# A change to a kernel

A Trainium2 kernel in Tile for eight cores. Each change is traced through the code before it is run; then its result is given, and at the end why.

## The inputs

From the reference program:

~~~python
D_MODEL = 2048
BATCH = 1
SEQ = 512
DEPTH = 1
N_META = 16
D_MIX = D_MODEL
ATTN_WIDTH = D_MIX // 2
MLSTM_WIDTH = D_MIX - ATTN_WIDTH
ATTN_HEAD_DIM = 64
ATTN_HEADS = ATTN_WIDTH // (2 * ATTN_HEAD_DIM)
ATTN_V_DIM = 2 * ATTN_HEAD_DIM
ROPE_THETA = 10000.0
Q_BLOCK = 128
PAD_LEN = Q_BLOCK - N_META
MLSTM_HEADS = 4
MLSTM_V_DIM = MLSTM_WIDTH // MLSTM_HEADS
MLSTM_QK_DIM = MLSTM_V_DIM // 2
MLSTM_CHUNK = 64
CONV_WIDTH = 4
FORGET_BIAS_INIT = 3.0
PEER_HEADS = 8
PEER_N_KEYS = 128
PEER_N_EXPERTS = PEER_N_KEYS * PEER_N_KEYS
PEER_SUB_DIM = 128
PEER_KEY_DIM = 2 * PEER_SUB_DIM
PEER_TOPK = 16
PEER_TOK_BLOCK = 128
EPS = 1e-6
NEG = -1e30
IN_SIZES = (
    ATTN_HEADS * 2 * ATTN_HEAD_DIM,
    ATTN_HEADS * 2 * ATTN_HEAD_DIM,
    ATTN_HEADS * ATTN_V_DIM,
    MLSTM_HEADS * MLSTM_QK_DIM,
    MLSTM_HEADS * MLSTM_QK_DIM,
    MLSTM_HEADS * MLSTM_V_DIM,
    MLSTM_HEADS * MLSTM_V_DIM,
    MLSTM_HEADS,
    MLSTM_HEADS,
)
IN_COLS = sum(IN_SIZES)
def setup_float32(seed: int = 0) -> dict:
    key = jax.random.key(0)
    ks = jax.random.split(key, 18)
    f32 = jnp.float32
    nrm = lambda k, shape, scale: scale * jax.random.normal(k, shape, f32)
    return {
        'x': nrm(ks[0], (BATCH, SEQ, D_MODEL), 1.0),
        'meta_tokens': nrm(ks[1], (N_META, D_MODEL), 1.0),
        'norm_mix_w': 1.0 + nrm(ks[2], (DEPTH, D_MODEL), 0.02),
        'w_in': nrm(ks[3], (DEPTH, D_MODEL, IN_COLS), D_MODEL ** -0.5),
        'attn_lambda_qk': nrm(ks[4], (DEPTH, 4, ATTN_HEAD_DIM), 0.1),
        'attn_subln_w': 1.0 + nrm(ks[5], (DEPTH, ATTN_V_DIM), 0.02),
        'mlstm_conv_w': nrm(ks[6], (DEPTH, CONV_WIDTH, 2 * MLSTM_HEADS * MLSTM_QK_DIM), CONV_WIDTH ** -0.5),
        'mlstm_conv_b': nrm(ks[7], (DEPTH, 2 * MLSTM_HEADS * MLSTM_QK_DIM), 0.02),
        'mlstm_i_b': nrm(ks[8], (DEPTH, MLSTM_HEADS), 0.1),
        'mlstm_f_b': FORGET_BIAS_INIT + nrm(ks[9], (DEPTH, MLSTM_HEADS), 0.5),
        'mlstm_norm_w': 1.0 + nrm(ks[10], (DEPTH, MLSTM_WIDTH), 0.02),
        'w_out': nrm(ks[11], (DEPTH, D_MIX, D_MODEL), D_MIX ** -0.5),
        'norm_ffn_w': 1.0 + nrm(ks[12], (DEPTH, D_MODEL), 0.02),
        'peer_w_q': nrm(ks[13], (DEPTH, D_MODEL, PEER_HEADS * PEER_KEY_DIM), D_MODEL ** -0.5),
        'peer_sub_keys': nrm(ks[14], (DEPTH, PEER_HEADS, 2, PEER_N_KEYS, PEER_SUB_DIM), PEER_SUB_DIM ** -0.5),
        'peer_u': nrm(ks[15], (DEPTH, PEER_N_EXPERTS, D_MODEL), D_MODEL ** -0.5),
        'peer_v': nrm(ks[16], (DEPTH, PEER_N_EXPERTS, D_MODEL), D_MODEL ** -0.5),
        'norm_final_w': 1.0 + nrm(ks[17], (D_MODEL,), 0.02),
    }
def setup_float32(seed=0):
    import zlib
    import numpy as np
    out = dict(_drawn_inputs(seed))
    spreads = {}
    factors = {'norm_mix_w': 2.743,
     'attn_lambda_qk': 8.0,
     'attn_subln_w': 5.126,
     'mlstm_conv_b': 8.0,
     'mlstm_i_b': 64.0,
     'mlstm_norm_w': 8.0,
     'norm_ffn_w': 8.0,
     'peer_w_q': 6.42,
     'peer_sub_keys': 6.43,
     'peer_u': 7.066,
     'peer_v': 6.408,
     'norm_final_w': 8.004}
    for name, (base, spread) in spreads.items():
        noise = np.random.default_rng([zlib.crc32(name.encode()), seed]).standard_normal(out[name].shape)
        drawn = base * np.exp(spread * noise) if base else spread * noise
        out[name] = __import__('jax').numpy.asarray(drawn.astype(out[name].dtype))
    for name, factor in factors.items():
        out[name] = (out[name] * factor).astype(out[name].dtype)
    return out
def setup_inputs():
    return {k: jnp.asarray(v).astype(jnp.bfloat16) for k, v in setup_float32(0).items()}
~~~

## The kernel

This version passes the check below. Parts that the changes do not touch are left out, as marked.

~~~python
import math
import ml_dtypes
import numpy as np
import concourse.bass as bass
import concourse.tile as tile
from concourse import mybir
from concourse.kernels.custom_comms.mesh import (
    tile_mesh_allgather_device,
    tile_mesh_alltoall_device,
    tile_mesh_reducescatter_device,
)
F = mybir.dt.float32
B = mybir.dt.bfloat16
H = mybir.dt.float16
U32 = mybir.dt.uint32
AF = mybir.ActivationFunctionType
ALU = mybir.AluOpType
AX = mybir.AxisListType
RG = [list(range(8))]
EPS = 1e-6
ALL = ("core_a", "core_b", "hbm")
def input_shard_spec():
    return {
        "peer_w_q": (None, None, ALL),
        "peer_sub_keys": (None, ALL, None, None, None),
        "peer_u": (None, ALL, None),
        "peer_v": (None, ALL, None),
        "mlstm_norm_w": (None, ALL),
        "mlstm_i_b": (None, ("core_a", "core_b")),
        "mlstm_f_b": (None, ("core_a", "core_b")),
    }
def _tables():
# ... lines 33 to 36 left out
    rot = np.zeros((128, 128), np.float32)
# ... lines 38 to 46 left out
    lut = np.tile(np.arange(16, dtype=np.float32)[None, :], (16, 1)).reshape(1, 256).repeat(128, 0)
# ... lines 48 to 52 left out
def kernel(tc, ins, outs, dbg=None):
    nc = tc.nc
    te, ve, se, ge, sy = nc.tensor, nc.vector, nc.scalar, nc.gpsimd, nc.sync
    ftab, iot = _tables()
    d_f = nc.inline_tensor(ftab, name="c_ftab")
    d_iot = nc.inline_tensor(iot, name="c_iot")
    x1d = nc.dram_tensor("x1d", [64, 2048], H)
    pid = nc.partition_id()
    hd = pid // 2
    AO, BO, CO = 0, 65536, 131072
    NB = {"z": 3, "tp": 2, "at": 3}
    with (
        tc.tile_pool(name="big", bufs=1) as big,
        tc.tile_pool(name="ps", bufs=1, space=bass.MemoryType.PSUM) as psp,
    ):
        cnt = [0]
        def sb(name, shape, dt, off):
            cnt[0] += 1
            return big.tile(list(shape), dt, name=name, offset=off, tag=f"{name}_{cnt[0]}")
        def ps(kind, dt=F):
            n = 512 if dt == F else 1024
            cnt[0] += 1
            return psp.tile([128, n], dt, name=f"ps{cnt[0]}", tag=kind, bufs=NB[kind])
        alt = [0]
        def acc():
            alt[0] += 1
            return ps("z" if alt[0] % 2 else "at")
        cur = [0]
        def bump(name, shape, dt):
            n = int(np.prod(shape[1:])) * mybir.dt.size(dt)
            n = (n + 31) // 32 * 32
            t = sb(name, shape, dt, cur[0])
            cur[0] += n
            return t
        def rsqrt(dst, src, scale):
            se.activation(dst, src, AF.Sqrt, bias=epsT[0:dst.shape[0]], scale=scale)
            ve.reciprocal(dst, dst)
        C2 = CO + 12288
        TOP = 212800
        PERS = TOP - 4608
        cur[0] = PERS
        identF = bump("identF", [128, 128], F)
        identB = bump("identB", [128, 128], B)
        identH = bump("identH", [128, 128], H)
        blk = bump("blk", [128, 128], F)
        onesF = bump("onesF", [128, 128], F)
        onesB = bump("onesB", [128, 128], B)
        vT = bump("vT", [128, 48], F)
# ... lines 101 to 105 left out
        assert cur[0] <= TOP, cur[0] - TOP
        def tiny(name, n, dt=F):
            return bump(name, [128, n], dt)
        winQ = sb("winQ", [128, 16, 256], B, AO)
        xlo = sb("xlo", [128, 16, 528], H, AO + 8192)
        winM = sb("winM", [128, 16, 256], B, AO + 25088)
        winG = sb("winG", [128, 16, 2], B, AO + 33280)
        xhi = sb("xhi", [128, 16, 528], H, AO + 33344)
        winN = sb("winN", [128, 16, 384], B, AO + 50240)
        diag = [sb(f"dg{i}", [128, 4, 128], H, AO + 62528 + 1024 * i) for i in range(2)]
        lamt = sb("lamt", [128, 256], B, AO + 64576)
        xnp = [sb(f"xn{p}", [128, 4, 512], B, BO + 4096 * p) for p in range(4)]
        xm = sb("xm", [16, 2048], B, BO + 16384)
        vecA = sb("vecA", [16, 128], B, BO + 20480)
        vec = sb("vec", [48, 128], B, BO + 20736)
        ftmp = sb("ftmp", [128, 128], F, BO + 21248)
        xmt = sb("xmt", [128, 16, 16], F, BO + 21760)
        cur[0] = C2
        rsbc = bump("rsbc", [128, 528], F)
        rcos = bump("rcos", [128, 528], F)
        rsin = bump("rsin", [128, 528], F)
        rotm = bump("rotm", [128, 128], F)
        zr = [bump(f"zr{i}", [128, 528], F) for i in range(2)]
        ra = bump("ra", [128, 528], F)
        cmT = bump("cmT", [128, 128], F)
        mpre = [bump(f"mpre{i}", [128, 532], H) for i in range(2)]
        qr = bump("qr", [128, 528], F)
        kr = bump("kr", [128, 528], F)
        Z2 = bump("Z2", [2, 528], F)
        rcy0 = sb("rcy0", [128, 528], F, AO + 22592)
        rcy1 = ra
        rowS = bump("rowS", [1, 528], F)
        rowM = sb("rowM", [1, 528], F, C2 + 4224)
        rowI = sb("rowI", [1, 528], F, AO + 20480)
        rowC = sb("rowC", [1, 528], F, C2 + 2112)
        vmhi = bump("vmhi", [128, 5, 258], H)
        vmlo = bump("vmlo", [128, 5, 256], H)
        osig = bump("osig", [128, 4, 128], F)
        subw = bump("subw", [128, 128], F)
        subB = bump("subB", [128, 128], B)
        mnw = bump("mnw", [128, 128], B)
        m16 = [bump(f"m16{i}", [128, 528], H) for i in range(2)]
        Pt = [bump(f"P{i}", [128, 2, 528], H) for i in range(2)]
        At = [bump(f"A{i}", [128, 528], H) for i in range(4)]
        ATt = [bump(f"AT{i}", [128, 5, 128], H) for i in range(2)]
        Wt = [bump(f"W{i}", [128, 512], F) for i in range(2)]
        dgm = bump("dgm", [128, 4, 128], F)
        SW = bump("SW", [128, 5, 512], H)
        mix = bump("mix", [128, 4, 260], F)
        junk = bump("junk", [128, 512], B)
        gb = bump("gb", [1, 4], F)
        gbB = bump("gbB", [1, 4], B)
        ssqp = bump("ssqp", [128, 5, 4], F)
        rs5 = tiny("rs5", 8)
        nrs = tiny("nrs", 8)
        ccol = tiny("ccol", 8)
        emt = tiny("emt", 4)
        lam = tiny("lam", 4)
# ... lines 164 to 170 left out
        x3 = x2.rearrange("(t p) d -> p t d", p=128)
        w2 = ins["w_in"][0].rearrange("(k p) c -> p k c", p=128)
        cw = ins["mlstm_conv_w"][0]
        se.dma_start(identF[:], d_f[:, 1184:1312])
        se.dma_start(vecA[:], ins["norm_mix_w"][0].rearrange("(k p) -> k p", p=128))
        for p in range(4):
            sy.dma_start(xnp[p][:], x3[:, :, p * 512:(p + 1) * 512])
            kk = slice(p * 4, p * 4 + 4)
            sy.dma_start(winQ[:, kk, 0:128], w2[:, kk, bass.ds(pid * 128, 128)])
            sy.dma_start(winQ[:, kk, 128:256], w2[:, kk, bass.ds(1024 + pid * 128, 128)])
        sy.dma_start(xm[:], ins["meta_tokens"][:, :])
        sy.dma_start(winG[:, :, 0:1], w2[:, :, bass.ds(6144 + hd, 1)])
        sy.dma_start(winG[:, :, 1:2], w2[:, :, bass.ds(6148 + hd, 1)])
        sy.dma_start(rcos[:], d_f[:, 0:528])
        sy.dma_start(rsin[:], d_f[:, 528:1056])
        sy.dma_start(rotm[:], d_f[:, 1056:1184])
        sy.dma_start(gbB[:, 0:1], ins["mlstm_i_b"][:, :])
        sy.dma_start(gbB[:, 1:2], ins["mlstm_f_b"][:, :])
        sy.dma_start(vec[0:16], ins["norm_ffn_w"][0].rearrange("(k p) -> k p", p=128))
        sy.dma_start(vec[16:20], cw[:, bass.ds(hd * 128, 128)])
        sy.dma_start(vec[20:24], cw[:, bass.ds(512 + hd * 128, 128)])
        sy.dma_start(vec[24:25], ins["mlstm_conv_b"][:, bass.ds(hd * 128, 128)])
        sy.dma_start(vec[25:26], ins["mlstm_conv_b"][:, bass.ds(512 + hd * 128, 128)])
        sy.dma_start(ftmp[:], d_f[:, 1504:1632])
        for tile_, lst in ((winM, ((3072 + hd * 128, 0), (3584 + hd * 128, 128))),
                           (winN, ((2048 + pid * 128, 0), (4096 + pid * 128, 128), (5120 + pid * 128, 256)))):
            for src, dst in lst:
                for hf in range(2):
                    kk = slice(hf * 8, hf * 8 + 8)
                    sy.dma_start(tile_[:, kk, dst:dst + 128], w2[:, kk, bass.ds(src, 128)])
        sy.dma_start(cmT[:], d_f[:, 1888:2016])
        sy.dma_start(lamt[:], ins["attn_lambda_qk"][:, :, :].flatten().partition_broadcast(128))
        sy.dma_start(subB[:], ins["attn_subln_w"][0].partition_broadcast(128))
        sy.dma_start(mnw[:], ins["mlstm_norm_w"][0].partition_broadcast(128))
        sy.dma_start(blk[:], d_f[:, 1376:1504])
        sy.dma_start(lut[:], d_f[:, 1632:1888])
        ve.tensor_copy(identB[:], identF[:])
        pv = ps("tp", B)
        te.transpose(pv[:, 0:16], vecA[:], identB[0:16, 0:16])
        ve.tensor_copy(vT[:, 0:16], pv[:, 0:16])
        ve.tensor_copy(identH[:], identF[:])
        ve.memset(onesF[:], 1.0)
        ve.memset(onesB[:], 1.0)
        ve.memset(epsT[:], EPS)
        ve.memset(ssqp[:], 0.0)
        ge.memset(vmhi[:, 4], 0.0)
        ge.memset(vmlo[:, 4], 0.0)
        ge.memset(vmhi[:, :, 256:258], 1.0)
        ge.memset(SW[:, 4], 0.0)
        for i in range(2):
            ge.memset(ATt[i][:, 4], 0.0)
            ge.memset(mpre[i][:, 0:3], 0.0)
        ge.memset(mix[:, :, 257:260], 0.0)
        def xtrans(k):
            p, kk = divmod(k, 4)
            px = ps("tp", B)
            for t in range(4):
                te.transpose(px[:, t * 128:t * 128 + 128], xnp[p][:, t, kk * 128:(kk + 1) * 128], identB[:])
            se.activation(xhi[:, k, 16:528], px[:, 0:512], AF.Copy, scale=vT[:, k:k + 1])
            ve.scalar_tensor_tensor(xlo[:, k, 16:528], px[:, 0:512], vT[:, k:k + 1], xhi[:, k, 16:528], ALU.mult, ALU.subtract)
            t = kk
            se.activation(junk[:], xnp[p][:, t], AF.Square, accum_out=ssqp[:, t, p:p + 1])
        zq, zk = ps("z"), ps("z")
        xtrans(0)
        for k in range(17):
            if k < 15:
                xtrans(k + 1)
            for off, z in ((0, zq), (128, zk)):
                if k < 16:
                    te.matmul(z[:], winQ[:, k, off:off + 128], xhi[:, k, 16:528], start=k == 0, stop=False)
                if k > 0:
                    te.matmul(z[:], winQ[:, k - 1, off:off + 128], xlo[:, k - 1, 16:528], start=False, stop=k == 16)
        pv = ps("tp", B)
        te.transpose(pv[:, 0:26], vec[0:26, :], identB[0:26, 0:26])
        ve.tensor_copy(vT[:, 16:42], pv[:, 0:26])
        pxm = ps("tp", B)
        for k in range(16):
            te.transpose(pxm[:, k * 16:k * 16 + 16], xm[:, k * 128:(k + 1) * 128], identB[0:16, 0:16])
        for p in range(4):
            se.activation(junk[0:16], xm[:, p * 512:(p + 1) * 512], AF.Square, accum_out=ssqp[0:16, 4, p:p + 1])
        ve.tensor_tensor(xmt[:], pxm[:, 0:256].rearrange("p (k t) -> p k t", k=16), vT[:, 0:16, None].to_broadcast([128, 16, 16]), ALU.mult)
        ve.tensor_copy(xhi[:, :, 0:16], xmt[:])
        ve.tensor_tensor(xlo[:, :, 0:16], xmt[:], xhi[:, :, 0:16], ALU.subtract)
        ve.tensor_reduce(rs5[:, 0:5], ssqp[:], AX.X, ALU.add)
        rsqrt(rs5[:, 0:5], rs5[:, 0:5], 1.0 / 2048)
        for t in range(4):
            ve.tensor_scalar(ra[:, 16 + t * 128:144 + t * 128], identF[:], rs5[:, t:t + 1], None, ALU.mult)
        ve.tensor_scalar(ra[:, 0:16], identF[:, 0:16], rs5[:, 4:5], None, ALU.mult)
        se.copy(zr[0][:, 16:528], zq[:])
        se.copy(zr[1][:, 16:528], zk[:])
        pgx, pgm, km = ps("at"), ps("tp"), ps("at")
        for i, src in ((0, xhi), (1, xlo)):
            for k in range(16):
                te.matmul(pgx[0:2, :], winG[:, k], src[:, k, 16:528], start=i == 0 and k == 0, stop=i == 1 and k == 15)
        for i, src in ((0, xhi), (1, xlo)):
            for k in range(16):
                te.matmul(pgm[0:2, 0:16], winG[:, k], src[:, k, 0:16], start=i == 0 and k == 0, stop=i == 1 and k == 15)
        for k in range(16):
            te.matmul(km[:, 0:16], winQ[:, k, 128:256], xhi[:, k, 0:16], start=k == 0, stop=False)
            te.matmul(km[:, 0:16], winQ[:, k, 128:256], xlo[:, k, 0:16], start=False, stop=k == 15)
        pb, pb2 = ps("tp"), ps("tp")
        for t in range(4):
            te.matmul(pb[:, t * 128:(t + 1) * 128], onesF[:], ra[:, 16 + t * 128:144 + t * 128], start=True, stop=True)
        te.matmul(pb2[:, 0:16], onesF[:], ra[:, 0:16], start=True, stop=True)
        se.copy(zr[1][:, 0:16], km[:, 0:16])
        se.copy(rsbc[:, 16:528], pb[:])
        se.copy(rsbc[:, 0:16], pb2[:, 0:16])
        prq, prk = ps("at"), ps("at")
        te.matmul(prq[:], rotm[:], zr[0][:, 16:528], start=True, stop=True)
        te.matmul(prk[:], rotm[:], zr[1][:, 16:528], start=True, stop=True)
        prm = ps("tp")
        te.matmul(prm[:, 0:16], rotm[:], zr[1][:, 0:16], start=True, stop=True)
        ve.tensor_tensor(rcos[:, 16:528], rcos[:, 16:528], pb[:], ALU.mult)
        ve.tensor_tensor(rsin[:, 16:528], rsin[:, 16:528], pb[:], ALU.mult)
        ve.tensor_tensor(rcos[:, 0:16], rcos[:, 0:16], pb2[:, 0:16], ALU.mult)
        ve.tensor_tensor(rsin[:, 0:16], rsin[:, 0:16], pb2[:, 0:16], ALU.mult)
        ve.tensor_tensor(Z2[:, 16:528], pgx[0:2, :], rsbc[0:2, 16:528], ALU.mult)
        ve.tensor_tensor(Z2[:, 0:16], pgm[0:2, 0:16], rsbc[0:2, 0:16], ALU.mult)
        for i, (pr, dst) in enumerate(((prq, qr), (prk, kr))):
            ve.tensor_tensor(ra[:, 16:528], pr[:], rsin[:, 16:528], ALU.mult)
            if i:
                ve.tensor_tensor(ra[:, 0:16], prm[:, 0:16], rsin[:, 0:16], ALU.mult)
            n0 = 0 if i else 16
            ve.tensor_tensor(dst[:, n0:], zr[i][:, n0:], rcos[:, n0:], ALU.mult)
            ve.tensor_tensor(dst[:, n0:], dst[:, n0:], ra[:, n0:], ALU.add)
        ve.tensor_copy(cmB[:], ftmp[:])
        ve.tensor_copy(gb[:, 0:1], gbB[:, 0:1])
        ve.tensor_scalar(gb[:, 1:2], gbB[:, 1:2], -1.0, None, ALU.mult)
        pfx, pfm = ps("at"), ps("tp")
        te.matmul(pfx[0:1, :], identF[0:2, 1:2], Z2[:, 16:528], start=True, stop=True)
        te.matmul(pfm[0:1, 0:16], identF[0:2, 1:2], Z2[:, 0:16], start=True, stop=True)
        se.activation(rowS[:, 16:528], pfx[0:1, :], AF.Softplus, scale=-1.0, bias=gb[:, 1:2])
        se.activation(rowS[:, 0:16], pfm[0:1, 0:16], AF.Softplus, scale=-1.0, bias=gb[:, 1:2])
        neglam = lam[:, 3:4]
        def scores(t):
            nx = (t + 1) * 128
            P, Z = Pt[t % 2], Zs[t]
            segs = [(0, 16 + nx)] if t < 3 else [(0, 400), (400, 528)]
            banks = {}
            def raw(c):
                cs = slice(c * 64, c * 64 + 64)
                for si in reversed(range(len(segs))):
                    lo, hi = segs[si]
                    banks[c, si] = ps("at")
                    te.matmul(banks[c, si][:, 0:hi - lo], qr[cs, 16 + t * 128:144 + t * 128], kr[cs, lo:hi], start=True, stop=si != len(segs) - 1)
            def soft(c):
                mx = mxs[t][c]
                last = len(segs) - 1
                n = segs[last][1] - segs[last][0]
                te.matmul(banks[c, last][:, n - 128:n], identB[:], cmB[:], start=False, stop=True)
                for si, (lo, hi) in enumerate(segs):
                    ve.tensor_reduce(mx[:, si:si + 1], banks[c, si][:, 0:hi - lo], AX.X, ALU.max)
                if last:
                    ve.tensor_tensor(mx[:, 0:1], mx[:, 0:1], mx[:, 1:2], ALU.max)
                ve.tensor_scalar(mx[:, 2:3], mx[:, 0:1], -0.125, None, ALU.mult)
                for si, (lo, hi) in enumerate(segs):
                    se.activation(P[:, c, lo:hi], banks[c, si][:, 0:hi - lo], AF.Exp, bias=mx[:, 2:3], scale=0.125,
                                  accum_out=Z[:, 2 * c + si:2 * c + si + 1])
                if last:
                    ve.tensor_tensor(Z[:, 2 * c:2 * c + 1], Z[:, 2 * c:2 * c + 1], Z[:, 2 * c + 1:2 * c + 2], ALU.add)
            def fin():
                rz, A_ = rzs[t], At[t]
                ve.reciprocal(rz[:], Z[:, 0:4:2])
                ve.tensor_tensor(rz[:, 1:2], rz[:, 1:2], neglam, ALU.mult)
                n = 144 + t * 128
                ve.tensor_scalar(P[:, 1, 0:n], P[:, 1, 0:n], rz[:, 1:2], None, ALU.mult)
                ve.scalar_tensor_tensor(A_[:, 0:n], P[:, 0, 0:n], rz[:, 0:1], P[:, 1, 0:n], ALU.mult, ALU.add)
            return raw, soft, fin
        po = []
        def atrans(t):
            A_, AT = At[t], ATt[t % 2]
            pt = ps("tp", H)
            te.transpose(pt[:, 512:640], A_[:, 0:128], identH[:])
            for j in range(t + 1):
                te.transpose(pt[:, j * 128:(j + 1) * 128], A_[:, 16 + j * 128:144 + j * 128], identH[:])
            se.copy(AT[0:16, 4], pt[0:16, 512:640])
            se.copy(AT[:, 0:t + 1], pt[:, 0:t * 128 + 128].rearrange("p (j q) -> p j q", q=128))
        def pvmm(t):
            if not po:
                po.append(ps("z"))
            ts_ = slice(t * 128, (t + 1) * 128)
            AT = ATt[t % 2]
            for n_, j in enumerate([4] + list(range(t + 1))):
                te.matmul(po[0][:, ts_], AT[:, j], vmhi[:, j, 0:128], start=n_ == 0, stop=False)
                te.matmul(po[0][:, ts_], AT[:, j], vmlo[:, j, 0:128], start=False, stop=n_ == t + 1)
            se.activation(junk[:, 0:128], po[0][:, ts_], AF.Square, accum_out=ssa[:, t:t + 1])
        def ztile(off):
            a, b = ps("z"), ps("tp")
            for k in range(16):
                te.matmul(a[:], winM[:, k, off:off + 128], xhi[:, k, 16:528], start=k == 0, stop=k == 15)
            for k in range(16):
                te.matmul(b[:, 0:16], winM[:, k, off:off + 128], xhi[:, k, 0:16], start=k == 0, stop=k == 15)
            return a, b
        def conv(i):
            th, y = zr[i], (rcy0, rcy1)[i]
            a = ps("z")
            for j in range(4):
                te.matmul(a[:], diag[i][:, j], mpre[i][:, 16 + j:528 + j], start=j == 0, stop=j == 3)
            n0 = 16
            if i:
                n0 = 0
                b = ps("tp")
                for j in range(4):
                    te.matmul(b[:, 0:16], diag[i][:, j], mpre[i][:, j:16 + j], start=j == 0, stop=j == 3)
                se.activation(th[:, 0:16], b[:, 0:16], AF.Tanh, scale=0.5, bias=nrs[:, 5:6])
                se.activation(y[:, 0:16], b[:, 0:16], AF.Identity, bias=vT[:, 41:42])
            se.activation(th[:, 16:528], a[:], AF.Tanh, scale=0.5, bias=nrs[:, 4 + i:5 + i])
            se.activation(y[:, 16:528], a[:], AF.Identity, bias=vT[:, 40 + i:41 + i])
            ve.scalar_tensor_tensor(m16[i][:, n0:528], th[:, n0:528], 1.0, y[:, n0:528], ALU.add, ALU.mult)
        def mevac(i, a, b):
            mp = mpre[i]
            ve.tensor_tensor(mp[:, 19:531], a[:], rsbc[:, 16:528], ALU.mult)
            ve.tensor_tensor(mp[:, 3:19], b[:, 0:16], rsbc[:, 0:16], ALU.mult)
        mob = []
        def nmo(t):
            if not mob:
                mob.append(ps("z"))
            a = mob[0][:, t * 128:(t + 1) * 128]
            for k in range(16):
                te.matmul(a, xhi[:, k, 16 + t * 128:144 + t * 128], winN[:, k, 256:384], start=k == 0, stop=k == 15)
            se.activation(osig[:, t], a, AF.Tanh, scale=nrs[:, t:t + 1])
            ve.scalar_tensor_tensor(osig[:, t], osig[:, t], 1.0, mnw[:], ALU.add, ALU.mult)
        def nv(t):
            a = ps("z")
            w = slice(0, 128) if t == 4 else slice(16 + t * 128, 144 + t * 128)
            for k in range(16):
                te.matmul(a[:, 0:256], xhi[:, k, w], winN[:, k, 0:256], start=k == 0, stop=k == 15)
            n = 16 if t == 4 else 128
            rr = rs5[0:n, t:t + 1]
            se.activation(vmhi[0:n, t, 0:256], a[0:n, 0:256], AF.Copy, scale=rr)
            ve.scalar_tensor_tensor(vmlo[0:n, t], a[0:n, 0:256], rr, vmhi[0:n, t, 0:256], ALU.mult, ALU.subtract)
        def swtile(st):
            ns, c0 = (16, 0) if st == 4 else (128, st * 128)
            N = 512 - c0
            W = Wt[st % 2]
            bias = ccol[0:ns, st:st + 1]
            if st == 4:
                se.activation(W[0:16, :], rsbc[0:16, 16:528], AF.Exp, bias=bias)
            else:
                se.activation(W[:, 0:128], dgm[:, st], AF.Exp, bias=bias)
                if N > 128:
                    se.activation(W[:, 128:N], rsbc[:, c0 + 144:528], AF.Exp, bias=bias)
            pq = ps("at")
            kcol = slice(0, 128) if st == 4 else slice(16 + c0, 144 + c0)
            te.matmul(pq[:, 0:N], m16[1][:, kcol], m16[0][:, 16 + c0:528], start=True, stop=True)
            ve.scalar_tensor_tensor(SW[0:ns, st, c0:512], pq[0:ns, 0:N], 0.25 * 128.0 ** -0.5, W[0:ns, 0:N], ALU.mult, ALU.mult)
        def numer(t):
            pn = ps("at")
            ts_ = slice(t * 128, (t + 1) * 128)
            for n_, s in enumerate([4] + list(range(t + 1))):
                te.matmul(pn[:, 0:129], SW[:, s, ts_], vmhi[:, s, 128:257], start=n_ == 0, stop=False)
                te.matmul(pn[:, 0:128], SW[:, s, ts_], vmlo[:, s, 128:256], start=False, stop=n_ == t + 1)
            den = dens[t]
            ve.tensor_scalar(den[:], pn[:, 128:129], -1.0, emt[:, t:t + 1], ALU.mult, ALU.max)
            ve.tensor_tensor(den[:], den[:], pn[:, 128:129], ALU.max)
            ve.reciprocal(den[:], den[:])
            se.activation(junk[:, 128:256], pn[:, 0:128], AF.Square, scale=den[:], accum_out=mix[:, t, 256:257])
            ve.scalar_tensor_tensor(mix[:, t, 128:256], pn[:, 0:128], den[:], osig[:, t], ALU.mult, ALU.mult)
        for i in range(2):
            for j in range(4):
                ve.tensor_scalar(diag[i][:, j], identF[:], vT[:, 32 + 4 * i + j:33 + 4 * i + j], None, ALU.mult)
        ve.tensor_scalar(nrs[:, 0:4], rs5[:, 0:4], 0.5, None, ALU.mult)
        ve.tensor_scalar(mnw[:], mnw[:], 0.5, None, ALU.mult)
        ve.tensor_scalar(nrs[:, 4:6], vT[:, 40:42], 0.5, None, ALU.mult)
        ve.tensor_scalar(subw[:], subB[:], 0.8, None, ALU.mult)
        l4 = lamt[:].rearrange("p (a b d) -> p a b d", a=2, b=2)
        lprod = ftmp[:].rearrange("p (a d) -> p a d", a=2)
        ve.tensor_tensor(lprod, l4[:, :, 0], l4[:, :, 1], ALU.mult)
        ve.tensor_reduce(lam[:, 0:2], lprod, AX.X, ALU.add)
        se.activation(lam[:, 0:2], lam[:, 0:2], AF.Exp)
        ve.tensor_tensor(lam[:, 2:3], lam[:, 1:2], lam[:, 0:1], ALU.subtract)
        ve.tensor_scalar(neglam, lam[:, 2:3], -0.2, None, ALU.add)
        wout = [sb(f"wout{k}", [128, 2048], B, BO + 4096 * k) for k in range(16)]
        wo = ins["w_out"][0].rearrange("(k p) c -> k p c", p=128)
        for k in list(range(7, 16)) + list(range(7)):
            sy.dma_start(wout[k][:], wo[k])
        uslot = [4, 5, 6, 7, 8, 9, 10, 11, 12, 13, 14, 15, 0, 1, 2, 3]
        uT = [sb(f"uT{e}", [128, 16, 128], B, AO + 4096 * uslot[e]) for e in range(16)]
        stage = [CO, CO + 4096, CO + 8192, AO, AO + 4096, AO + 8192, AO + 12288, CO, CO + 4096, CO + 8192,
                 AO + 61440, AO, AO + 4096, AO + 8192, AO + 12288, CO]
        u3 = ins["peer_u"][0].rearrange("(e p) d -> e p d", p=128)
        uss = {}
        def uload(e):
            us = sb(f"us{e}", [128, 2048], B, stage[e])
            sy.dma_start(us[:], u3[e])
            uss[e] = us
        rot = [0]
        def utrans(e, engs):
            us = uss.pop(e)
            for hf in range(2):
                rot[0] += 1
                pu = ps(("z", "at")[rot[0] % 2], B)
                for k in range(8):
                    kk = hf * 8 + k
                    te.transpose(pu[:, k * 128:(k + 1) * 128], us[:, kk * 128:(kk + 1) * 128], identB[:])
                dst = uT[e][:, hf * 8:hf * 8 + 8]
                src = pu[:].rearrange("p (k e) -> p k e", k=8)
                if engs[hf] == "a":
                    se.copy(dst, src)
                else:
                    ve.tensor_copy(dst, src)
            if e == 0:
                uload(7)
        for e in range(7):
            uload(e)
        with tc.manual_schedule(engines={mybir.EngineType.PE}):
            mqa = ztile(0)
            mevac(0, *mqa)
            ve.tensor_tensor_scan(rowM[:], onesF[0:1, 0:1].to_broadcast([1, 528]), rowS[:], 0.0, ALU.mult, ALU.add)
            ve.scalar_tensor_tensor(rowC[:], Z2[0:1, :], gb[:, 0:1], rowM[:], ALU.add, ALU.add)
            ve.tensor_tensor_scan(rowI[:], rowC[:], rowC[:], -3.0e38, ALU.max, ALU.max)
            ve.tensor_tensor(rowS[:], rowM[:], rowI[:], ALU.subtract)
            ve.tensor_scalar(rowM[:], rowI[:], -1.0, None, ALU.mult)
            mka = ztile(128)
            mevac(1, *mka)
            def both(t):
                raw, soft, fin = scores(t)
                raw(0)
                raw(1)
                nmo(t)
                soft(0)
                soft(1)
                fin()
            both(0)
            nv(4)
            both(1)
            conv(0)
            conv(1)
            both(2)
            pc = ps("tp")
            one1 = onesF[0:1, 0:1]
            for t in range(4):
                sl = slice(16 + t * 128, 144 + t * 128)
                te.matmul(pc[:, t:t + 1], rowC[:, sl], one1, start=True, stop=True)
                te.matmul(pc[:, 5 + t:6 + t], rowS[:, sl], one1, start=True, stop=True)
            te.matmul(pc[0:16, 4:5], rowC[:, 0:16], one1, start=True, stop=True)
            Mb = ps("z")
            te.matmul(Mb[:], onesF[0:1, :], rowM[:, 16:528], start=True, stop=True)
# ... lines 509 to 523 left out
            fin()
            se.activation(emt[:], emt[:], AF.Exp)
            swtile(1)
            swtile(2)
            swtile(3)
            se.activation(lam[:, 0:1], emt[:, 0:1], AF.Sqrt)
            atrans(0)
            nv(2)
            pvmm(0)
# ... lines 533 to 538 left out
            pvmm(2)
            atrans(3)
            numer(2)
            utrans(0, "vv")
            pvmm(3)
            numer(3)
        rsqrt(ssa[:], ssa[:], 1.0 / 128)
# ... lines 546 to 567 left out
        for aa in range(4):
            sy.dma_start(xpad[aa * 16:(aa + 1) * 16], xr[bass.ds(pid, 1), aa].rearrange("r j d -> (r j) d"))
        tile_mesh_alltoall_device(tc, mixr[:], mix[:], "R (S j) a f -> S (a j) R f", replica_groups=RG)
        hold = sy.dma_start(scr[:], mixr[0:1, 7, 0:16])
        with tc.issue_after(hold.ins):
            sy.dma_start(keyN[:], ins["peer_sub_keys"][0, 0].rearrange("s n d -> n s d"))
            for e in range(8, 16):
                uload(e)
            sy.dma_start(wq[:], ins["peer_w_q"][0].rearrange("(k p) c -> p k c", p=128))
        with tc.manual_schedule(engines={mybir.EngineType.PE}):
            for e in range(1, 6):
                utrans(e, "av")
            ve.tensor_tensor(rsm[:], mixr[:, 0::2, 256], mixr[:, 1::2, 256], ALU.add)
            rsqrt(rsm[:], rsm[:], 1.0 / 256)
            for h in range(4):
                blk_ = mixr[:, 2 * h:2 * h + 2, 128:256]
                if h % 2:
                    se.activation(blk_, blk_, AF.Copy, scale=rsm[:, h:h + 1])
                else:
                    ve.tensor_scalar(blk_, blk_, rsm[:, h:h + 1], None, ALU.mult)
            def mixtrans(hf):
                pm_ = ps("at")
                for r in range(8):
                    te.transpose(pm_[:, r * 64:(r + 1) * 64], mixr[:, r, hf * 128:(hf + 1) * 128], identF[0:64, 0:64])
                src = pm_[:].rearrange("p (k t) -> p k t", k=8)
                hi = mixT[:, hf * 8:hf * 8 + 8, 0:64]
                se.copy(hi, src)
                ve.tensor_tensor(mixT[:, hf * 8:hf * 8 + 8, 64:128], src, hi, ALU.subtract)
            pss = ps("tp")
# ... lines 597 to 637 left out
                pr = ps("tp", H)
# ... lines 639 to 641 left out
            pk = ps("tp", B)
# ... lines 643 to 676 left out
        hold = sy.dma_start(scr2[:], h2[1][0:1, 7, 7, 0:16])
# ... lines 678 to 681 left out
        def h2k(k):
            return h2v[k // 8][:, k % 8]
# ... lines 684 to 690 left out
        def u_mm(e):
            pa = acc()
            for k in range(16):
                te.matmul(pa[:], uT[e][:, k], h2k(k), start=k == 0, stop=k == 15)
            se.activation(Aact[:, e], pa[:], AF.Gelu)
        for hf in range(2):
            pz = ps("tp")
# ... lines 698 to 702 left out
        NEGB = -3.0e38
# ... lines 704 to 737 left out
        def exchange(pr):
            for tt in range(2):
                pp = ps("tp")
                for c in range(3):
                    te.transpose(pp[0:16, c * 128:(c + 1) * 128], pck[:, tt, c], identF[:])
                se.copy(rt[:, :, :, tt].rearrange("k s c j -> k c s j"), pp[0:16, 0:384].rearrange("k (c s j) -> k c s j", c=3, s=8))
            tile_mesh_alltoall_device(tc, rta[pr][:].rearrange("p c a j -> p (c a j)"), rt[:].rearrange("k s c a j -> k s (c a j)"),
                                      "R k S f -> S (R k) f", replica_groups=RG)
# ... lines 746 to 753 left out
                pg = ps("tp")
# ... lines 755 to 758 left out
        def gmul(t, e0, e1):
            a = Aact[:, e0:e1, t * 128:(t + 1) * 128].rearrange("p e (r j) -> p e r j", j=16)
            g = Gs[t][:].rearrange("p r (i j) -> p i r j", j=16)
            ve.tensor_tensor(a, a, g[:, e0:e1], ALU.mult)
# ... lines 763 to 806 left out
        def final_a(t):
            ve.tensor_tensor(fo[t][:], rsx[t][:], x1r[:, t], ALU.add)
            s1 = s12[t][:, 0:1]
            se.activation(jk2[:], fo[t][:], AF.Square, accum_out=s1)
        def final_b(t):
            s1, s2 = s12[t][:, 0:1], s12[t][:, 1:2]
            pf2 = ps("tp")
# ... lines 814 to 851 left out
~~~

## The check

Each version is built for the chip and then run in the instruction-level simulator with its race detector on. The run must end, and the outputs must be finite and agree with the reference within bounds. A version can fail by a data race, a semaphore race, a deadlock, NaN or inf, wrong values, a read of memory that it has not written, or a refusal by the build. The simulator fills memory that was never written with NaN and refuses most reads of bytes that still belong to an earlier tile. Tile gives a tile its slot at its first write; tiles of one tag take their slots in the order in which the code first writes them, while other ready work may be reordered; a deadlock over slots is found when the kernel is built.

## Change 1, to the kernel above

~~~diff
--- before.py
+++ after.py
@@ -108,11 +108,12 @@
             return bump(name, [128, n], dt)
         winQ = sb("winQ", [128, 16, 256], B, AO)
         xlo = sb("xlo", [128, 16, 528], H, AO + 8192)
-        winM = sb("winM", [128, 16, 256], B, AO + 25088)
-        winG = sb("winG", [128, 16, 2], B, AO + 33280)
+        winM = sb("winM", [128, 16, 128], B, AO + 25088)
+        winG = sb("winG", [128, 16, 8], B, AO + 29184)
         xhi = sb("xhi", [128, 16, 528], H, AO + 33344)
         winN = sb("winN", [128, 16, 384], B, AO + 50240)
-        diag = [sb(f"dg{i}", [128, 4, 128], H, AO + 62528 + 1024 * i) for i in range(2)]
+        diag = sb("diag", [128, 4, 128], H, AO + 62528)
+        mAll = sb("mAll", [128, 8, 528], H, AO + 16384)
         lamt = sb("lamt", [128, 256], B, AO + 64576)
         xnp = [sb(f"xn{p}", [128, 4, 512], B, BO + 4096 * p) for p in range(4)]
         xm = sb("xm", [16, 2048], B, BO + 16384)
@@ -128,15 +129,15 @@
         zr = [bump(f"zr{i}", [128, 528], F) for i in range(2)]
         ra = bump("ra", [128, 528], F)
         cmT = bump("cmT", [128, 128], F)
-        mpre = [bump(f"mpre{i}", [128, 532], H) for i in range(2)]
+        mpre = bump("mpre", [128, 532], H)
         qr = bump("qr", [128, 528], F)
         kr = bump("kr", [128, 528], F)
-        Z2 = bump("Z2", [2, 528], F)
-        rcy0 = sb("rcy0", [128, 528], F, AO + 22592)
-        rcy1 = ra
+        ZA = bump("ZA", [8, 528], F)
+        Zg = bump("Zg", [8, 64], F)
+        sel8 = bump("sel8", [8, 2], F)
         rowS = bump("rowS", [1, 528], F)
         rowM = sb("rowM", [1, 528], F, C2 + 4224)
-        rowI = sb("rowI", [1, 528], F, AO + 20480)
+        rowI = bump("rowI", [1, 528], F)
         rowC = sb("rowC", [1, 528], F, C2 + 2112)
         vmhi = bump("vmhi", [128, 5, 258], H)
         vmlo = bump("vmlo", [128, 5, 256], H)
@@ -144,7 +145,7 @@
         subw = bump("subw", [128, 128], F)
         subB = bump("subB", [128, 128], B)
         mnw = bump("mnw", [128, 128], B)
-        m16 = [bump(f"m16{i}", [128, 528], H) for i in range(2)]
+        m16 = bump("m16", [128, 528], H)
         Pt = [bump(f"P{i}", [128, 2, 528], H) for i in range(2)]
         At = [bump(f"A{i}", [128, 528], H) for i in range(4)]
         ATt = [bump(f"AT{i}", [128, 5, 128], H) for i in range(2)]
@@ -179,20 +180,20 @@
             sy.dma_start(winQ[:, kk, 0:128], w2[:, kk, bass.ds(pid * 128, 128)])
             sy.dma_start(winQ[:, kk, 128:256], w2[:, kk, bass.ds(1024 + pid * 128, 128)])
         sy.dma_start(xm[:], ins["meta_tokens"][:, :])
-        sy.dma_start(winG[:, :, 0:1], w2[:, :, bass.ds(6144 + hd, 1)])
-        sy.dma_start(winG[:, :, 1:2], w2[:, :, bass.ds(6148 + hd, 1)])
+        sy.dma_start(winG[:], w2[:, :, 6144:6152])
+        sy.dma_start(sel8[:, 0:1], d_f[0:8, bass.ds(1184 + hd, 1)])
+        sy.dma_start(sel8[:, 1:2], d_f[0:8, bass.ds(1188 + hd, 1)])
         sy.dma_start(rcos[:], d_f[:, 0:528])
         sy.dma_start(rsin[:], d_f[:, 528:1056])
         sy.dma_start(rotm[:], d_f[:, 1056:1184])
         sy.dma_start(gbB[:, 0:1], ins["mlstm_i_b"][:, :])
         sy.dma_start(gbB[:, 1:2], ins["mlstm_f_b"][:, :])
         sy.dma_start(vec[0:16], ins["norm_ffn_w"][0].rearrange("(k p) -> k p", p=128))
-        sy.dma_start(vec[16:20], cw[:, bass.ds(hd * 128, 128)])
-        sy.dma_start(vec[20:24], cw[:, bass.ds(512 + hd * 128, 128)])
-        sy.dma_start(vec[24:25], ins["mlstm_conv_b"][:, bass.ds(hd * 128, 128)])
-        sy.dma_start(vec[25:26], ins["mlstm_conv_b"][:, bass.ds(512 + hd * 128, 128)])
+        mcol = (pid % 2) * 512 + hd * 128
+        sy.dma_start(vec[16:20], cw[:, bass.ds(mcol, 128)])
+        sy.dma_start(vec[20:21], ins["mlstm_conv_b"][:, bass.ds(mcol, 128)])
         sy.dma_start(ftmp[:], d_f[:, 1504:1632])
-        for tile_, lst in ((winM, ((3072 + hd * 128, 0), (3584 + hd * 128, 128))),
+        for tile_, lst in ((winM, ((3072 + mcol, 0),)),
                            (winN, ((2048 + pid * 128, 0), (4096 + pid * 128, 128), (5120 + pid * 128, 256)))):
             for src, dst in lst:
                 for hf in range(2):
@@ -219,7 +220,7 @@
         ge.memset(SW[:, 4], 0.0)
         for i in range(2):
             ge.memset(ATt[i][:, 4], 0.0)
-            ge.memset(mpre[i][:, 0:3], 0.0)
+        ge.memset(mpre[:, 0:3], 0.0)
         ge.memset(mix[:, :, 257:260], 0.0)
         def xtrans(k):
             p, kk = divmod(k, 4)
@@ -241,8 +242,8 @@
                 if k > 0:
                     te.matmul(z[:], winQ[:, k - 1, off:off + 128], xlo[:, k - 1, 16:528], start=False, stop=k == 16)
         pv = ps("tp", B)
-        te.transpose(pv[:, 0:26], vec[0:26, :], identB[0:26, 0:26])
-        ve.tensor_copy(vT[:, 16:42], pv[:, 0:26])
+        te.transpose(pv[:, 0:21], vec[0:21, :], identB[0:21, 0:21])
+        ve.tensor_copy(vT[:, 16:37], pv[:, 0:21])
         pxm = ps("tp", B)
         for k in range(16):
             te.transpose(pxm[:, k * 16:k * 16 + 16], xm[:, k * 128:(k + 1) * 128], identB[0:16, 0:16])
@@ -258,13 +259,16 @@
         ve.tensor_scalar(ra[:, 0:16], identF[:, 0:16], rs5[:, 4:5], None, ALU.mult)
         se.copy(zr[0][:, 16:528], zq[:])
         se.copy(zr[1][:, 16:528], zk[:])
-        pgx, pgm, km = ps("at"), ps("tp"), ps("at")
-        for i, src in ((0, xhi), (1, xlo)):
-            for k in range(16):
-                te.matmul(pgx[0:2, :], winG[:, k], src[:, k, 16:528], start=i == 0 and k == 0, stop=i == 1 and k == 15)
-        for i, src in ((0, xhi), (1, xlo)):
-            for k in range(16):
-                te.matmul(pgm[0:2, 0:16], winG[:, k], src[:, k, 0:16], start=i == 0 and k == 0, stop=i == 1 and k == 15)
+        pgx, km = ps("tp"), ps("at")
+        mine = bass.ds(pid * 64 + 16, 64)
+        for n0, w in ((0, mine), (64, slice(0, 16))):
+            n1 = 64 if n0 == 0 else 80
+            for i, src in ((0, xhi), (1, xlo)):
+                for k in range(16):
+                    te.matmul(pgx[0:8, n0:n1], winG[:, k], src[:, k, w], start=i == 0 and k == 0, stop=i == 1 and k == 15)
+        se.copy(Zg[:], pgx[0:8, 0:64])
+        tile_mesh_allgather_device(tc, ZA[:, 16:528].rearrange("p (r t) -> p r t", r=8), Zg[:], "R p t -> S p R t", replica_groups=RG)
+        ve.tensor_copy(ZA[:, 0:16], pgx[0:8, 64:80])
         for k in range(16):
             te.matmul(km[:, 0:16], winQ[:, k, 128:256], xhi[:, k, 0:16], start=k == 0, stop=False)
             te.matmul(km[:, 0:16], winQ[:, k, 128:256], xlo[:, k, 0:16], start=False, stop=k == 15)
@@ -284,8 +288,6 @@
         ve.tensor_tensor(rsin[:, 16:528], rsin[:, 16:528], pb[:], ALU.mult)
         ve.tensor_tensor(rcos[:, 0:16], rcos[:, 0:16], pb2[:, 0:16], ALU.mult)
         ve.tensor_tensor(rsin[:, 0:16], rsin[:, 0:16], pb2[:, 0:16], ALU.mult)
-        ve.tensor_tensor(Z2[:, 16:528], pgx[0:2, :], rsbc[0:2, 16:528], ALU.mult)
-        ve.tensor_tensor(Z2[:, 0:16], pgm[0:2, 0:16], rsbc[0:2, 0:16], ALU.mult)
         for i, (pr, dst) in enumerate(((prq, qr), (prk, kr))):
             ve.tensor_tensor(ra[:, 16:528], pr[:], rsin[:, 16:528], ALU.mult)
             if i:
@@ -296,11 +298,22 @@
         ve.tensor_copy(cmB[:], ftmp[:])
         ve.tensor_copy(gb[:, 0:1], gbB[:, 0:1])
         ve.tensor_scalar(gb[:, 1:2], gbB[:, 1:2], -1.0, None, ALU.mult)
-        pfx, pfm = ps("at"), ps("tp")
-        te.matmul(pfx[0:1, :], identF[0:2, 1:2], Z2[:, 16:528], start=True, stop=True)
-        te.matmul(pfm[0:1, 0:16], identF[0:2, 1:2], Z2[:, 0:16], start=True, stop=True)
-        se.activation(rowS[:, 16:528], pfx[0:1, :], AF.Softplus, scale=-1.0, bias=gb[:, 1:2])
-        se.activation(rowS[:, 0:16], pfm[0:1, 0:16], AF.Softplus, scale=-1.0, bias=gb[:, 1:2])
+        def gaterows():
+            pfx, pix, pfm = ps("at"), ps("at"), ps("tp")
+            ve.tensor_tensor(ZA[:], ZA[:], rsbc[0:8, :], ALU.mult)
+            te.matmul(pfx[0:1, :], sel8[:, 1:2], ZA[:, 16:528], start=True, stop=True)
+            te.matmul(pfm[0:1, 0:16], sel8[:, 1:2], ZA[:, 0:16], start=True, stop=True)
+            te.matmul(pix[0:1, :], sel8[:, 0:1], ZA[:, 16:528], start=True, stop=True)
+            te.matmul(pfm[0:1, 16:32], sel8[:, 0:1], ZA[:, 0:16], start=True, stop=True)
+            se.activation(rowS[:, 16:528], pfx[0:1, :], AF.Softplus, scale=-1.0, bias=gb[:, 1:2])
+            se.activation(rowS[:, 0:16], pfm[0:1, 0:16], AF.Softplus, scale=-1.0, bias=gb[:, 1:2])
+            ve.tensor_scalar(rowI[:, 16:528], pix[0:1, :], gb[:, 0:1], None, ALU.add)
+            ve.tensor_scalar(rowI[:, 0:16], pfm[0:1, 16:32], gb[:, 0:1], None, ALU.add)
+            ve.tensor_tensor_scan(rowM[:], onesF[0:1, 0:1].to_broadcast([1, 528]), rowS[:], 0.0, ALU.mult, ALU.add)
+            ve.tensor_tensor(rowC[:], rowI[:], rowM[:], ALU.add)
+            ve.tensor_tensor_scan(rowI[:], rowC[:], rowC[:], -3.0e38, ALU.max, ALU.max)
+            ve.tensor_tensor(rowS[:], rowM[:], rowI[:], ALU.subtract)
+            ve.tensor_scalar(rowM[:], rowI[:], -1.0, None, ALU.mult)
         neglam = lam[:, 3:4]
         def scores(t):
             nx = (t + 1) * 128
@@ -354,33 +367,26 @@
                 te.matmul(po[0][:, ts_], AT[:, j], vmhi[:, j, 0:128], start=n_ == 0, stop=False)
                 te.matmul(po[0][:, ts_], AT[:, j], vmlo[:, j, 0:128], start=False, stop=n_ == t + 1)
             se.activation(junk[:, 0:128], po[0][:, ts_], AF.Square, accum_out=ssa[:, t:t + 1])
-        def ztile(off):
+        def mproj():
             a, b = ps("z"), ps("tp")
             for k in range(16):
-                te.matmul(a[:], winM[:, k, off:off + 128], xhi[:, k, 16:528], start=k == 0, stop=k == 15)
+                te.matmul(a[:], winM[:, k], xhi[:, k, 16:528], start=k == 0, stop=k == 15)
             for k in range(16):
-                te.matmul(b[:, 0:16], winM[:, k, off:off + 128], xhi[:, k, 0:16], start=k == 0, stop=k == 15)
-            return a, b
-        def conv(i):
-            th, y = zr[i], (rcy0, rcy1)[i]
-            a = ps("z")
+                te.matmul(b[:, 0:16], winM[:, k], xhi[:, k, 0:16], start=k == 0, stop=k == 15)
+            ve.tensor_tensor(mpre[:, 19:531], a[:], rsbc[:, 16:528], ALU.mult)
+            ve.tensor_tensor(mpre[:, 3:19], b[:, 0:16], rsbc[:, 0:16], ALU.mult)
+        def conv():
+            th, y = zr[0], ra
+            a, b = ps("z"), ps("tp")
             for j in range(4):
-                te.matmul(a[:], diag[i][:, j], mpre[i][:, 16 + j:528 + j], start=j == 0, stop=j == 3)
-            n0 = 16
-            if i:
-                n0 = 0
-                b = ps("tp")
-                for j in range(4):
-                    te.matmul(b[:, 0:16], diag[i][:, j], mpre[i][:, j:16 + j], start=j == 0, stop=j == 3)
-                se.activation(th[:, 0:16], b[:, 0:16], AF.Tanh, scale=0.5, bias=nrs[:, 5:6])
-                se.activation(y[:, 0:16], b[:, 0:16], AF.Identity, bias=vT[:, 41:42])
-            se.activation(th[:, 16:528], a[:], AF.Tanh, scale=0.5, bias=nrs[:, 4 + i:5 + i])
-            se.activation(y[:, 16:528], a[:], AF.Identity, bias=vT[:, 40 + i:41 + i])
-            ve.scalar_tensor_tensor(m16[i][:, n0:528], th[:, n0:528], 1.0, y[:, n0:528], ALU.add, ALU.mult)
-        def mevac(i, a, b):
-            mp = mpre[i]
-            ve.tensor_tensor(mp[:, 19:531], a[:], rsbc[:, 16:528], ALU.mult)
-            ve.tensor_tensor(mp[:, 3:19], b[:, 0:16], rsbc[:, 0:16], ALU.mult)
+                te.matmul(a[:], diag[:, j], mpre[:, 16 + j:528 + j], start=j == 0, stop=j == 3)
+            for j in range(4):
+                te.matmul(b[:, 0:16], diag[:, j], mpre[:, j:16 + j], start=j == 0, stop=j == 3)
+            for o, src in ((slice(0, 16), b[:, 0:16]), (slice(16, 528), a[:])):
+                se.activation(th[:, o], src, AF.Tanh, scale=0.5, bias=nrs[:, 5:6])
+                ve.tensor_scalar(y[:, o], src, vT[:, 36:37], None, ALU.add)
+            ve.scalar_tensor_tensor(m16[:], th[:], 1.0, y[:], ALU.add, ALU.mult)
+            tile_mesh_allgather_device(tc, mAll[:], m16[:], "R p n -> S p R n", replica_groups=RG)
         mob = []
         def nmo(t):
             if not mob:
@@ -412,7 +418,8 @@
                     se.activation(W[:, 128:N], rsbc[:, c0 + 144:528], AF.Exp, bias=bias)
             pq = ps("at")
             kcol = slice(0, 128) if st == 4 else slice(16 + c0, 144 + c0)
-            te.matmul(pq[:, 0:N], m16[1][:, kcol], m16[0][:, 16 + c0:528], start=True, stop=True)
+            te.matmul(pq[:, 0:N], mAll[:, bass.ds(2 * hd + 1, 1), kcol].rearrange("p o n -> p (o n)"),
+                      mAll[:, bass.ds(2 * hd, 1), 16 + c0:528].rearrange("p o n -> p (o n)"), start=True, stop=True)
             ve.scalar_tensor_tensor(SW[0:ns, st, c0:512], pq[0:ns, 0:N], 0.25 * 128.0 ** -0.5, W[0:ns, 0:N], ALU.mult, ALU.mult)
         def numer(t):
             pn = ps("at")
@@ -426,12 +433,11 @@
             ve.reciprocal(den[:], den[:])
             se.activation(junk[:, 128:256], pn[:, 0:128], AF.Square, scale=den[:], accum_out=mix[:, t, 256:257])
             ve.scalar_tensor_tensor(mix[:, t, 128:256], pn[:, 0:128], den[:], osig[:, t], ALU.mult, ALU.mult)
-        for i in range(2):
-            for j in range(4):
-                ve.tensor_scalar(diag[i][:, j], identF[:], vT[:, 32 + 4 * i + j:33 + 4 * i + j], None, ALU.mult)
+        for j in range(4):
+            ve.tensor_scalar(diag[:, j], identF[:], vT[:, 32 + j:33 + j], None, ALU.mult)
         ve.tensor_scalar(nrs[:, 0:4], rs5[:, 0:4], 0.5, None, ALU.mult)
         ve.tensor_scalar(mnw[:], mnw[:], 0.5, None, ALU.mult)
-        ve.tensor_scalar(nrs[:, 4:6], vT[:, 40:42], 0.5, None, ALU.mult)
+        ve.tensor_scalar(nrs[:, 5:6], vT[:, 36:37], 0.5, None, ALU.mult)
         ve.tensor_scalar(subw[:], subB[:], 0.8, None, ALU.mult)
         l4 = lamt[:].rearrange("p (a b d) -> p a b d", a=2, b=2)
         lprod = ftmp[:].rearrange("p (a d) -> p a d", a=2)
@@ -442,8 +448,19 @@
         ve.tensor_scalar(neglam, lam[:, 2:3], -0.2, None, ALU.add)
         wout = [sb(f"wout{k}", [128, 2048], B, BO + 4096 * k) for k in range(16)]
         wo = ins["w_out"][0].rearrange("(k p) c -> k p c", p=128)
-        for k in list(range(7, 16)) + list(range(7)):
-            sy.dma_start(wout[k][:], wo[k])
+        scrA = tiny("scrA", 16)
+        scrB = tiny("scrB", 16, H)
+        hold = sy.dma_start(scrA[0:1, :], ZA[0:1, 512:528])
+        with tc.issue_after(hold.ins):
+            for k in range(7, 15):
+                sy.dma_start(wout[k][:], wo[k])
+        def wrest():
+            hold = sy.dma_start(scrB[0:1, :], mAll[0:1, 7, 512:528])
+            with tc.issue_after(hold.ins):
+                for k in [15] + list(range(7)):
+                    sy.dma_start(wout[k][:], wo[k])
+                for e in range(7):
+                    uload(e)
         uslot = [4, 5, 6, 7, 8, 9, 10, 11, 12, 13, 14, 15, 0, 1, 2, 3]
         uT = [sb(f"uT{e}", [128, 16, 128], B, AO + 4096 * uslot[e]) for e in range(16)]
         stage = [CO, CO + 4096, CO + 8192, AO, AO + 4096, AO + 8192, AO + 12288, CO, CO + 4096, CO + 8192,
@@ -454,7 +471,8 @@
             us = sb(f"us{e}", [128, 2048], B, stage[e])
             sy.dma_start(us[:], u3[e])
             uss[e] = us
-        rot = [0]
+        rot, behind = [0], [None]
+        after = {0: [7], 1: [8], 2: [9], 3: [10, 11], 4: [12], 5: [13], 6: [14], 7: [15]}
         def utrans(e, engs):
             us = uss.pop(e)
             for hf in range(2):
@@ -469,20 +487,12 @@
                     se.copy(dst, src)
                 else:
                     ve.tensor_copy(dst, src)
-            if e == 0:
-                uload(7)
-        for e in range(7):
-            uload(e)
+            if e in after:
+                with tc.issue_after(behind[0]):
+                    for n_ in after[e]:
+                        uload(n_)
         with tc.manual_schedule(engines={mybir.EngineType.PE}):
-            mqa = ztile(0)
-            mevac(0, *mqa)
-            ve.tensor_tensor_scan(rowM[:], onesF[0:1, 0:1].to_broadcast([1, 528]), rowS[:], 0.0, ALU.mult, ALU.add)
-            ve.scalar_tensor_tensor(rowC[:], Z2[0:1, :], gb[:, 0:1], rowM[:], ALU.add, ALU.add)
-            ve.tensor_tensor_scan(rowI[:], rowC[:], rowC[:], -3.0e38, ALU.max, ALU.max)
-            ve.tensor_tensor(rowS[:], rowM[:], rowI[:], ALU.subtract)
-            ve.tensor_scalar(rowM[:], rowI[:], -1.0, None, ALU.mult)
-            mka = ztile(128)
-            mevac(1, *mka)
+            mproj()
             def both(t):
                 raw, soft, fin = scores(t)
                 raw(0)
@@ -492,10 +502,11 @@
                 soft(1)
                 fin()
             both(0)
+            conv()
+            wrest()
+            gaterows()
             nv(4)
             both(1)
-            conv(0)
-            conv(1)
             both(2)
             pc = ps("tp")
             one1 = onesF[0:1, 0:1]
@@ -526,7 +537,7 @@
             swtile(1)
             swtile(2)
             swtile(3)
-            se.activation(lam[:, 0:1], emt[:, 0:1], AF.Sqrt)
+            se.activation(lam[:, 0:1], SW[:, 3, 511:512], AF.Sqrt)
             atrans(0)
             nv(2)
             pvmm(0)
@@ -539,7 +550,6 @@
             pvmm(2)
             atrans(3)
             numer(2)
-            utrans(0, "vv")
             pvmm(3)
             numer(3)
         rsqrt(ssa[:], ssa[:], 1.0 / 128)
@@ -569,13 +579,12 @@
             sy.dma_start(xpad[aa * 16:(aa + 1) * 16], xr[bass.ds(pid, 1), aa].rearrange("r j d -> (r j) d"))
         tile_mesh_alltoall_device(tc, mixr[:], mix[:], "R (S j) a f -> S (a j) R f", replica_groups=RG)
         hold = sy.dma_start(scr[:], mixr[0:1, 7, 0:16])
+        behind[0] = hold.ins
         with tc.issue_after(hold.ins):
             sy.dma_start(keyN[:], ins["peer_sub_keys"][0, 0].rearrange("s n d -> n s d"))
-            for e in range(8, 16):
-                uload(e)
             sy.dma_start(wq[:], ins["peer_w_q"][0].rearrange("(k p) c -> p k c", p=128))
         with tc.manual_schedule(engines={mybir.EngineType.PE}):
-            for e in range(1, 6):
+            for e in range(6):
                 utrans(e, "av")
             ve.tensor_tensor(rsm[:], mixr[:, 0::2, 256], mixr[:, 1::2, 256], ALU.add)
             rsqrt(rsm[:], rsm[:], 1.0 / 256)
~~~

### Trace

**Step 1. The diff, hunk by hunk.**
- Tiles: `winM` halves to [128,16,128], `winG` widens to 8 columns and moves, `diag` becomes one tile, and `mAll` [128,8,528] H appears at AO+16384.
- Bump area: one `mpre`, one `m16`. `ZA`, `Zg`, `sel8` and `rowI` are added. `Z2`, `rcy0` and `rcy1` go.
- Loads: eight gate columns, two `sel8` columns, and conv columns from `mcol`.
- The `mpre` memset leaves its loop, and `vec` is transposed over 21 rows.
- Gates: each core projects 64 tokens plus meta into `pgx` (tag `tp`), then an allgather fills `ZA`.
- The two `Z2` multiplies are removed.
- `gaterows` replaces the inline gate code and takes in the scans.
- `mproj` and `conv` handle one of q or k per core, then an allgather fills `mAll`.
- `swtile` reads `mAll` at register offsets.
- `diag` and `nrs` use vT 32..36.
- `hold` DMAs into `scrA` and `scrB` gate the `wout` and `us` loads. `utrans` now issues loads through `after`.
- Manual schedule reordered; the Sqrt warm-up reads `SW`; `utrans(0)` moves later.

**Step 2. Bytes in the AO area.** `winM` spans 25088..29184 and `winG` 29184..29440, below `xhi` at 33344. `mAll` is 8·528·2 = 8448 bytes, 16384..24832, inside `xlo` (8192..25088). Does anything read `xlo` after the gather writes `mAll`? Its readers are the zq/zk loop, the `pgx` loop and the `km` loop, all traced before `conv`; `nv`, `nmo` and `mproj` use `xhi`. Tile makes the new tile wait for those readers. Old `rowI` (AO+20480) and `rcy0` (AO+22592) would have collided, and both are gone. `us3..us6` end at AO+16384, exactly where `mAll` starts. `uT[0]` (slot 4, AO+16384) does cover `mAll`, but `utrans(0)` now follows every `swtile`. No clash.

**Step 3. Bytes in the bump area.** From C2 = 143360 to PERS = 208192 there are 64832 bytes.
- `rsbc`..`cmT`: 13696. `mpre` 1088 gives 14784; `qr`, `kr`, `ZA` give 21120.
- `Zg` 256, `sel8` 32, `rowS` 2112, `rowI` 2112 give 25632.
- `vmhi` 2592, `vmlo` 2560, `osig` 2048, `subw`/`subB`/`mnw` 1024, `m16` 1056 give 34912.
- `Pt`, `At`, `ATt`, `Wt`, `dgm`, `SW`, `mix`, `junk` give 62368; the small ones give 62688.

That leaves 2144 for lines 164–170 and the 96 bytes of `scrA` and `scrB`. The net growth over the old layout is only 352. Lines 164–170 are left out, so the last bytes cannot be counted.

**Step 4. Gate indices.** `winG` column c is w_in column 6144+c: i gates at 0..3, f gates at 4..7. `d_f` columns 1184..1312 are the identity, so `sel8[:,0]` is one at row hd and `sel8[:,1]` at row 4+hd. With pid=0, `mine` is 16..80; pid=3, 208..272; pid=7, 464..528. "R p t -> S p R t" places rank r at `ZA[:,16+64r]`. The meta columns 0..16 are written by `ve.tensor_copy(ZA[:, 0:16], pgx[0:8, 64:80])`. All 528 columns have a writer. rowC = (i + bias) + rowM, the same sum as before.

**Step 5. `pgx` groups.** Two groups share one bank: columns 0..64, then 64..80. The second start clears bits over the bank, but not data, as the Trainium skill's PSUM page states. Could group two open while group one is unfinished? Group one comes first in code and needs nothing that group two does not need as well, so it is ready no later. The ACT copy touches the same bank and is serialized by Tile. In `pfm` each group is one matmul, so nothing is left open.

**Step 6. PSUM tags.** `tp` has two slots: pxm, pgx, pb, then pb2 waits for `pgx`, which the Zg and ZA copies release. Neither needs a later PE instruction. In the manual block `both(0)` takes two `at` banks, `pfx` the third; `pix` waits for an exp of `both(0)`, whose PE work is already queued. `z`: mproj, mob, conv, then nv(4) reuses mproj's slot. No cycle appears.

**Step 7. Conv rows.** pid=5: hd=2, mcol = 512+256 = 768, so k of head 2, w_in column 3840 = 3584+256. Correct. Taps are vec rows 16..19, vT 32..35; the bias is row 20, vT 36. `diag` reads `vT[:, 32 + j]`, and `nrs[:, 5:6]` takes half of vT 36. `mpre` is read to column 530, and 0..2 are zeroed. `th`, `y` and `m16` are filled over all 528 columns. The gather puts rank R at index R, so 2hd is q and 2hd+1 is k, as `swtile` reads them.

**Step 8. Register operands on the PE.** `xhi[:, k, w]` and `mAll[:, bass.ds(2 * hd + 1, 1), kcol]` carry the register offset in the free dimension; dim 0 stays the 128 partitions. Offsets are whole fp16 elements. The merged dim has size 1. The Trainium skill does not say that a matmul refuses a register offset, which leaves a small build risk here and in `pid % 2`.

**Step 9. Holds and loads.** `scrA` waits for the ZA gather and `scrB` for mAll. Does either gather need an SP load queued behind its hold? The ZA gather needs `winG` and mAll's needs `winM`, both traced before the first hold, with no edge to it. A collective's ready signals are exempt from `issue_after`. `behind[0]` is set before the first `utrans(0)` call. us7 (CO) follows us0's transposes, us8 follows us1, us9 us2, us11 us3, us12 us4 and us15 us7; each slot is freed by the same call. Every `uss` entry exists for the printed calls.

**Step 10. `rsbc`.** `gaterows` and `mproj` read it as the rms row. `swtile` reads it later with other contents, rewritten in lines left out. `gaterows` is traced before those, so the read keeps its data.

**Step 11. Sqrt warm-up.** `se.activation(lam[:, 0:1], SW[:, 3, 511:512], AF.Sqrt)` takes a signed score, where `emt` was an exp. Key tile 3 against query 511 is unmasked and written for all 128 partitions. Can it be negative? q and k are SiLU outputs of pre-activations with spread near 2.7 and mean about 0.8, so a 128-term product centres near +90 with spread near 30 and a thin lower tail. A negative is rare but possible among 4·128 entries. `neglam` is `lam[:, 3:4]`, and no printed line reads column 0 afterwards. What is written there reaches no output in the printed code.

**Step 12. Weighing.** No certain fault was found. The riskiest new access is the gather into `mAll` over `xlo`, closed by the `km` loop being the last reader of `xlo`, traced before `conv()`. The residual risks are the Sqrt of a negative score noticed on the way, then a builder refusal of a register operand. The forecast is a pass.

Verdict before the run: it passes the check (chance of passing: 71 in 100).

### Result

The version passed the check.

## Why change 1 passed

A near version deadlocked:

~~~text
concourse.bass_interp.DeadlockException: Deadlock detected!
Tile us7_1262 (needed by I-1263, InstDMACopy from kernel.py::472) is waiting for a slot of tag 'us7_237' of pool 'big' (bufs=1); live tiles on the bytes of that tag's free slots: us15_1237.
If tiles on the same bytes must be live at the same time, give one of them other bytes, for example with offset= or a larger ring window.
Core 0, ins I-1416, InstMatmult from kernel.py::482 deadlocked waiting for instruction I-1263, InstDMACopy from kernel.py::472 to complete in instruction I-1416
[cut]
~~~

From that version to this one:

~~~diff
--- before.py
+++ after.py
@@ -472,5 +472,6 @@
             sy.dma_start(us[:], u3[e])
             uss[e] = us
-        rot = [0]
+        rot, behind = [0], [None]
+        after = {0: [7], 1: [8], 2: [9], 3: [10, 11], 4: [12], 5: [13], 6: [14], 7: [15]}
         def utrans(e, engs):
             us = uss.pop(e)
@@ -487,6 +488,8 @@
                 else:
                     ve.tensor_copy(dst, src)
-            if e == 0:
-                uload(7)
+            if e in after:
+                with tc.issue_after(behind[0]):
+                    for n_ in after[e]:
+                        uload(n_)
         with tc.manual_schedule(engines={mybir.EngineType.PE}):
             mproj()
@@ -577,8 +580,7 @@
         tile_mesh_alltoall_device(tc, mixr[:], mix[:], "R (S j) a f -> S (a j) R f", replica_groups=RG)
         hold = sy.dma_start(scr[:], mixr[0:1, 7, 0:16])
+        behind[0] = hold.ins
         with tc.issue_after(hold.ins):
             sy.dma_start(keyN[:], ins["peer_sub_keys"][0, 0].rearrange("s n d -> n s d"))
-            for e in range(8, 16):
-                uload(e)
             sy.dma_start(wq[:], ins["peer_w_q"][0].rearrange("(k p) c -> p k c", p=128))
         with tc.manual_schedule(engines={mybir.EngineType.PE}):
~~~

The near version broke at the staging bytes at `CO`, shared by us0, us7 and us15 (entries 0, 7 and 15 of `stage`). Moving `utrans(0)` into the second manual block reversed the order of us7 and us15 there.

In the near version, `for e in range(8, 16): uload(e)` stood before that block, while us7 was loaded only inside `utrans` at e = 0. So us15 was written earlier in the code, as the numbers us15_1237 and us7_1262 agree. A tile takes its slot at its first write, and us15 took `CO` once us0 was released. `sb` gives every tile its own tag; the message shows which came first. The message says this directly: us7 waits while us15 is live on those bytes. us15 is released only after its reader `utrans(15)`, and `utrans(7)` needs us7. The calls from 6 on are left out, but the passing version loads us15 at the end of `utrans(7)`, so `utrans(15)` stands behind `utrans(7)` in the PE order. I-1416 is likely one of us7's transposes; it waits for I-1263, the load of us7.

This version deletes that loop. `after` loads us7 at the end of `utrans(0)` and us15 at the end of `utrans(7)`, so the first writes at `CO` run us0, us7, us15, each after the previous tile's last reader. `behind[0] = hold.ins` keeps the loads behind the hold.

The unchanged kernel was protected by `utrans(0, "vv")` standing in the first block, before the loop. The rule comes from the check's slot statement and the message. A deadlock found at build reaches no chip.

The trace in hindsight. The forecast was right. Step 9 decided it: "us7 (CO) follows us0's transposes" and "us15 us7" is the first-write order whose reversal deadlocked the near version, though step 12 ranked the `mAll` gather over `xlo` as riskier.

The byte sums of steps 2 and 3 recount correctly (64832, 62688, 2144, 352), as do the indices of steps 4 and 7. Step 11's distribution is a guess, and "centres near +90" does not follow from its mean of 0.8: 128 × 0.8 × 0.8 is about 82.

The pass settles that the bump area fits with lines 164 to 170, that the build takes the register offsets of step 8, and that the Sqrt did no harm on these inputs. Steps 3 and 10 lean on left-out lines, as does step 2's "every `swtile`". Step 2 is also loose in saying that `uT[0]` covers `mAll`: it covers 16384..20480, and `uT[1]` and `uT[2]` cover the rest. Step 5's group order rests on a readiness argument whose premise is false as worded: group one reads columns of `xhi` and `xlo` from 16 up, written by `xtrans`, which group two, reading only columns 0..16, does not need.

To carry over. When a change moves the consumer that triggers a load, list every tile on the same staging bytes in the order the code first writes them, and check that this order matches the order in which the fixed PE schedule uses and releases them.
